# A change to a kernel

A Trainium2 kernel in raw Bass. Each change is traced through the code before it is run; then its result is given, and at the end why.

## The inputs

From the reference program:

~~~python
D_MODEL = 1024
BATCH = 1
SEQ = 1024
DEPTH = 1
DEC_BATCH = 8
DEC_SEQ = 1
PAST_LEN = 2048
PAGE_SIZE = 128
MIX_W = D_MODEL
ATTN_W = MIX_W // 2
POOL_W = MIX_W - ATTN_W
HEAD_DIM = 64
N_HEADS = ATTN_W // (2 * HEAD_DIM)
V_DIM = 2 * HEAD_DIM
IN_COLS = 3 * ATTN_W + POOL_W
POOL_WINDOWS = (2, 4, 8, 16)
N_POOL_GROUPS = len(POOL_WINDOWS)
POOL_GW = POOL_W // N_POOL_GROUPS
POOL_BUF = max(POOL_WINDOWS) - 1
ROPE_THETA = 10000.0
Q_BLOCK = 128
N_EXPERTS = 64
TOP_K = 8
N_EXPERT_GROUPS = 8
TOPK_GROUPS = 4
EXPERT_DIM = 256
SHARED_DIM = 256
ROUTED_SCALE = 2.5
MOE_BLOCK = 128
EPS = 1e-6
kernel_name = "hybrid_diffattn_pool_moe_step"
~~~

The reference program's inputs, by name, type and shape:

~~~text
x_prompt: float32 [1, 1024, 1024]
x_sample: float32 [8, 1, 1024]
c_prompt: float32 [1, 1024]
c_sample: float32 [8, 1024]
cache_k: float32 [1, 160, 128, 4, 128]
cache_v: float32 [1, 160, 128, 4, 128]
state_pool: float32 [1, 8, 15, 512]
page_table: int32 [8, 16]
ada_w: float32 [1, 1024, 6144]
ada_b: float32 [1, 6144]
pre_mix_g: float32 [1, 1024]
post_mix_g: float32 [1, 1024]
pre_ffn_g: float32 [1, 1024]
post_ffn_g: float32 [1, 1024]
w_in: float32 [1, 1024, 2048]
w_out: float32 [1, 1024, 1024]
lambda_q1: float32 [1, 64]
lambda_k1: float32 [1, 64]
lambda_q2: float32 [1, 64]
lambda_k2: float32 [1, 64]
subln_g: float32 [1, 128]
pool_w: float32 [1, 4, 128, 128]
pool_scale: float32 [1, 512]
router_w: float32 [1, 1024, 64]
router_bias: float32 [1, 64]
expert_w_gate: float32 [1, 64, 1024, 256]
expert_w_up: float32 [1, 64, 1024, 256]
expert_w_down: float32 [1, 64, 256, 1024]
shared_w_gate: float32 [1, 1024, 256]
shared_w_up: float32 [1, 1024, 256]
shared_w_down: float32 [1, 256, 1024]
~~~

## The kernel

This version passes the check below. Parts that the changes do not touch are left out, as marked.

~~~python
import math
from contextlib import ExitStack, contextmanager
import numpy as np
import concourse.bass as bass
from concourse import mybir
F32 = mybir.dt.float32
F32R = mybir.dt.float32r
I32 = mybir.dt.int32
U32 = mybir.dt.uint32
ALU = mybir.AluOpType
ACT = mybir.ActivationFunctionType
AX_X = mybir.AxisListType.X
RED = bass.bass_isa.ReduceOp
P = 128
D = 1024
KC = D // P
SEQ = 1024
NT = SEQ // P
# ... lines 19 to 39 left out
NTOK = SEQ + NS
# ... lines 41 to 49 left out
MODS = 6
# ... lines 51 to 65 left out
    half = HD // 2
# ... lines 67 to 118 left out
        self.eng, self.sem, self.base, self.n = eng, sem, 0, 0
# ... lines 120 to 133 left out
def build(nc, ins, outs):
    (x_prompt, x_sample, c_prompt, c_sample, cache_k, cache_v, state_pool, page_table, ada_w, ada_b,
# ... lines 136 to 140 left out
    with ctx:
        ctx.enter_context(nc.allow_non_contiguous_dma(reason="small tables"))
        base = nc.sbuf_base + (-nc.sbuf_base) % 64
        def place(name, kb, shape, dt=F32):
            return nc.alloc_sbuf_tensor_at(name, shape, dt, offset=base + int(kb * 1024))
        used = []
        def sem(name, keep=False):
            s = nc.alloc_semaphore(name)
            if not keep:
                used.append(s)
            return s
# ... lines 152 to 157 left out
        ps = ctx.enter_context(nc.psum_tensor("ps", [P, 8, 512], F32))
# ... lines 159 to 163 left out
        x1_d = dram("x1_d", (NTOK, D))
        h2_d = dram("h2_d", (NTOK, D))
# ... lines 166 to 175 left out
        mods = place("mods", 17, [P, MODS, D])
# ... lines 177 to 181 left out
        B1, A1, G1, B2, A2, G2 = range(MODS)
# ... lines 183 to 198 left out
        gain_of = {A1: (pre_mix_g, 1.0), G1: (post_mix_g, 0.0), A2: (pre_ffn_g, 1.0), G2: (post_ffn_g, 0.0)}
# ... lines 200 to 235 left out
        x_in = [sem(f"x_in{j}") for j in range(2)]
# ... lines 237 to 265 left out
        with nc.Block() as block:
            @block.sync
            def _(sp):
# ... lines 269 to 272 left out
                def load_x(n):
                    src = x_prompt[0][(n - 1) * P:n * P, :] if n else x_sample.rearrange("b s d -> (b s) d")
                    wait(sp, h_made, max(n - 1, 2) if n >= 2 else 0)
                    sp.dma_start(xb[n % 2][0:P if n else NS, :], src).then_inc(x_in[n % 2], 16)
# ... lines 277 to 310 left out
                load_x(1)
                load_ada(2)
                load_ada(3)
                load_x(0)
# ... lines 315 to 324 left out
                load_x(2)
# ... lines 326 to 340 left out
                load_x(3)
                for n in range(1, NT + 1):
                    load_keys(read_by(n - 1) + (4 if n > 1 else 0), read_by(n - 1) + AHEAD + 4 if n > 1 else 4)
                    if n + 3 <= NT:
                        load_x(n + 3)
# ... lines 346 to 353 left out
                    if n == 6:
                        sp.wait_ge(mod_out, 64 * (MODS - 2))
                        sp.dma_start(mods[:, 2:, :].rearrange("p m d -> p (m d)"), mod_d[NS, 2 * D:].partition_broadcast(P)
# ... lines 357 to 374 left out
            def _(act):
# ... lines 376 to 404 left out
                def ada_copy(n, bank):
# ... lines 406 to 411 left out
                    act.activation(ae[:, n % 2, :], ps[0:AROWS, bank, 0:P], ACT.Copy).then_inc(ada_here, 1)
# ... lines 413 to 443 left out
                for m in (A1, B1):
                    act.activation(mods[:, m, :], ps[:, 2 * m:2 * m + 2, :].rearrange("p b n -> p (b n)"), ACT.Copy
# ... lines 446 to 469 left out
            def _(pe):
                def ada(n, bank, col):
                    pe.wait_ge(ada_in[ada_buf(n)], 16 * (ada_turn(n) + 1))
                    for k in range(KC):
                        for g in range(4):
                            m = pe.matmul(ps[32 * g:32 * g + NS + 1, bank, col:col + P], cT[:, k, 0:NS + 1],
                                          adaw[ada_buf(n)][:, k, g * P:(g + 1) * P], start=(k == 0), stop=(k == KC - 1))
                    m.then_inc(ada_mm, 1)
                def spread(m, row, rows, bank, done):
                    pe.wait_ge(folded, m + 1)
                    for j in range(2):
                        for g in range(4):
                            last = pe.matmul(ps[0:rows, bank + j, g * P:(g + 1) * P],
# ... lines 483 to 505 left out
                def project(n, bank, col, free, done=None):
# ... lines 507 to 509 left out
                    for k in range(KC):
                        m = pe.matmul(ps[:, bank, :], hT[:, k, :], w_in_sb[:, k, col * AW:(col + 1) * AW],
# ... lines 512 to 603 left out
            def _(dve):
# ... lines 605 to 621 left out
                def squares(n, rows):
                    a = 4 * (n % 2)
                    x = xb[n % 2][0:rows, :]
                    dve.wait_ge(x_in[n % 2], 16 * (n // 2 + 1))
# ... lines 626 to 711 left out
                modulate(1, P, mods[:, A1, :], mods[:, B1, :])
# ... lines 713 to 717 left out
                modulate(2, P, mods[:, A1, :], mods[:, B1, :])
# ... lines 719 to 727 left out
                for n in range(1, NT + 1):
                    if 1 < n < NT:
                        modulate(n + 1, P, mods[:, A1, :], mods[:, B1, :])
# ... lines 731 to 733 left out
                    key_sums(read_by(n - 1), early_end)
                    if n == 1:
                        pooled(0, NS)
                    rope(n, P)
                    if 2 <= n <= 5:
                        fold(n)
                    key_sums(early_end, read_by(n))
                    pooled(n, P)
        free_semaphores()
        NI = NT * NH
        V_RING, V_FIRST, V_STEP = 7, 3, 11
        W_STEPS = 4
        def pages_of(s):
            return range(max(0, (s - V_FIRST) * V_STEP), max(0, min(NS * NPG, (s - V_FIRST + 1) * V_STEP)))
        def closed_in(s):
            return [p // NPG for p in pages_of(s) if p % NPG == NPG - 1]
        dead = at["cos"][0] * 4 / 1024
        h2T = place("h2T", dead, [P, KC, P])
        q_h = [place(f"q_h{j}", dead + 4 + 2 * j, [P, NH, P]) for j in range(2)]
        junk = place("junk", dead + 8, [P, 512])
        junk_o = place("junk_o", 15.25, [P, P])
        msr = place("msr", dead + 10, [P, KC, NS])
        msh = place("msh", dead + 10.25, [P, KC, NS], F32R)
        assert dead + 10.5 <= at["iota_e"][0] * 4 / 1024
        msl = place("msl", 14.125, [P, KC, NS], F32R)
        h2Ts = place("h2Ts", 14.125, [P, KC, NS])
        t3 = place("t3", 17, [P, D])
        m_sb = place("m_sb", 21, [P, D])
        ex2 = [[place(f"ex2_{j}{m}", 73 + 8 * j + 4 * m, [P, SEQ]) for m in range(2)] for j in range(2)]
        wtsT = [place(f"wtsT{j}", 89 + 4 * j, [P, NT, P]) for j in range(2)]
        wtmp = place("wtmp", 94.5, [P, NS, NPG + 1, NH])
        vring = [place(f"vring{j}", 97 + 2 * j, [P, AW]) for j in range(V_RING)]
        vsn = place("vsn", 111, [NS, AW])
        lg = place("lg", 113, [P, NT + 1, NE])
        rw = place("rw", 115.25, [P, KC, NE])
        wV = place("wV", 117.25, [P, NS, NPG + 1, NH])
        o_h = place("o_h", 119.5, [P, NH, P])
        mixp = place("mixp", 121.5, [P, NH, P])
        mix_hi = place("mix_hi", 123.5, [P, KC, P], F32R)
        mix_lo = place("mix_lo", 127.5, [P, KC, P], F32R)
        x1b = place("x1b", 131.5, [P, D])
        VROWS = 32 * 3 + NH
        dec = place("dec", 135.5, [VROWS, AW])
        dm = place("dm", 137.5, [P, 4, NS * HM])
        s2 = [place(f"s2{j}", 138.5 + 0.03125 * j, [P, 8]) for j in range(4)]
        so = place("so", 138.625, [P, 12])
        s3 = place("s3", 138.6875, [P, 12])
        sS = place("sS", 138.75, [NS * NH, 12])
        w_raw = place("w_raw", 139, [P, KC, D])
# ... lines 783 to 788 stand in the diff
        mS = place("mS", 101, [NS, D])
        xS = place("xS", 105, [NS, D])
        gS = place("gS", 109, [NS, D])
        s_gu = place("s_gu", 41, [P, 2, KC * F])
        s_dn = place("s_dn", 57, [P, FC, D])
        rbias = place("rbias", 207.125, [P, NE])
        sw_in, rb_in = sem("sw_in", keep=True), sem("rb_in", keep=True)
        w_here = [sem(f"w_here{j}") for j in range(2)]
        w_hi_made, w_lo_made = sem("w_hi_made"), sem("w_lo_made")
        rw_in, vsn_in = sem("rw_in"), sem("vsn_in")
        q_in = [sem(f"attn_q_in{j}") for j in range(2)]
        v_in = [sem(f"v_in{j}") for j in range(V_RING)]
        v_used, dec_mm, dec_here, dec_out = sem("v_used"), sem("dec_mm"), sem("dec_here"), sem("dec_out")
        dmax, gmax, sc_sub, sc_exp, dsum, gsum, wv_made, dve2 = (
            sem("dmax"), sem("gmax"), sem("sc_sub"), sem("sc_exp"), sem("dsum"), sem("gsum"), sem("wv_made"), sem("dve2"))
        s_done = [sem(f"s_done{m}") for m in range(2)]
        nmax_here = [sem(f"nmax_here{m}") for m in range(2)]
        exp_done = [sem(f"exp_done{m}") for m in range(2)]
        w_made, wt_tr, wt_here, pv_done, o_here, o_sq, o_scaled, oT_tr = (
            sem("w_made"), sem("wt_tr"), sem("wt_here"), sem("pv_done"), sem("o_here"), sem("o_sq"), sem("o_scaled"), sem("oT_tr"))
        mixp_in, hi_pool, lo_pool, hi_att, lo_att = (
            sem("mixp_in"), sem("hi_pool"), sem("lo_pool"), sem("hi_att"), sem("lo_att"))
        m_mm, m_here, ss_m, t_made, x_in, x1_made, ss_x, t2_made, h2_made = (
            sem("m_mm"), sem("m_here"), sem("ss_m"), sem("t_made"), sem("attn_x_in"), sem("x1_made"), sem("ss_x"), sem("t2_made"),
            sem("h2_made"))
        h2_tr, h2T_here, r_mm, lg_here = sem("h2_tr"), sem("h2T_here"), sem("r_mm"), sem("lg_here")
        x1_out, h2_out, h2T_out, v_out = sem("x1_out"), sem("h2_out"), sem("h2T_out"), sem("attn_v_out")
        lg_zero = sem("lg_zero")
        o_root, m_root, x_root, m_bias, x_bias, samp_sq, samp_root = (
            sem("o_root"), sem("m_root"), sem("x_root"), sem("m_bias"), sem("x_bias"), sem("samp_sq"), sem("samp_root"))
        od_in, od_made, od_tr, od_here, mpS_in, msh_made, msl_made = (
            sem("od_in"), sem("od_made"), sem("od_tr"), sem("od_here"), sem("mpS_in"), sem("msh_made"), sem("msl_made"))
        mS_mm, mS_here, aS_in, gS_in, bS_in, xS_in, tS_made, x1S_made, h2S_made = (
            sem("mS_mm"), sem("mS_here"), sem("aS_in"), sem("gS_in"), sem("bS_in"), sem("xS_in"), sem("tS_made"),
            sem("x1S_made"), sem("h2S_made"))
        h2S_tr, h2S_here, rS_mm, lgS_here, samp_out = (
            sem("h2S_tr"), sem("h2S_here"), sem("rS_mm"), sem("lgS_here"), sem("samp_out"))
        with nc.Block() as block:
            @block.sync
            def _(sp):
                def load_q(i):
                    if i >= 2:
                        sp.wait_ge(s_done[0], NH * (i - 1))
                        sp.wait_ge(s_done[1], NH * (i - 1))
                    sp.dma_start(q_h[i % 2][:, :, :], qT_d[:, :, i * P:(i + 1) * P].rearrange("h p t -> p h t")
                                 ).then_inc(q_in[i % 2], 16)
                def load_pooled(i):
                    if i:
# ... lines 837 to 852 stand in the diff
                def load_values(p):
                    page = sp.value_load(tbl[0:1, p:p + 1], min_val=0, max_val=cache_v.shape[1] - 1)
                    vals, = addressed(sp, cv[bass.ds(page, 1)].rearrange("o p d -> p (o d)"))
                    if p >= V_RING:
                        sp.wait_ge(v_used, p - V_RING + 1)
                    sp.dma_start(vring[p % V_RING][:, :], vals).then_inc(v_in[p % V_RING], 16)
                load_q(0)
                wv = w_out[0].rearrange("(c p) n -> p c n", p=P)
                for j in range(2):
                    sp.dma_start(w_raw[:, 4 * j:4 * j + 4, :], wv[:, 4 * j:4 * j + 4, :]).then_inc(w_here[j], 16)
                load_q(1)
                load_pooled(0)
                load_x(0)
                sp.dma_start(vsn[:, :], samp_d[:, 2, :]).then_inc(vsn_in, 16)
                sp.dma_start(rw[:, :, :], router_w[0].rearrange("(p k) e -> p k e", k=KC)).then_inc(rw_in, 16)
                for p in range(V_RING):
                    load_values(p)
                for s in range(NI):
                    i, k = s // NH, s % NH
                    for p in pages_of(s):
                        if p + V_RING < NS * NPG:
                            load_values(p + V_RING)
                    if s == 15:
                        sp.dma_start(v_prompt[0, 0].rearrange("(n p) h d -> p n (h d)", p=P), v_all[:, :, :]).then_inc(v_out, 16)
                        sp.wait_ge(dec_out, 16 * NS)
                        for seq in range(NS):
                            sp.dma_start(od_part[seq * NH:(seq + 1) * NH, :, :],
                                         dec_d[seq].rearrange("(q r) (g d) -> (r g) q d", q=4, g=NH)[0:NH * NH:NH + 1, :, :]
                                         ).then_inc(od_in, 16)
                        sp.dma_start(msr[:, NH:, :], mix_d[0, :, NH:, 0:NS]).then_inc(mpS_in, 16)
                        sp.dma_start(xS[:, :], x_sample.rearrange("b s d -> (b s) d")).then_inc(xS_in, 16)
                        sp.dma_start(gS[:, :], mod_d[0:NS, G1 * D:(G1 + 1) * D]).then_inc(gS_in, 16)
                        sp.dma_start(aS[:, :], mod_d[0:NS, A2 * D:(A2 + 1) * D]).then_inc(aS_in, 16)
                    if k == 0 and i >= 1:
                        if i + 1 < NT:
                            load_q(i + 1)
                        load_pooled(i)
                        if i >= 4:
                            store_h2T(i - 4)
                        if i >= 3:
                            load_x(i - 2)
                    if k == 1 and i >= 3:
                        store_h2(i - 3)
                    if k == 2 and i >= 2:
                        store_x1(i - 2)
                    if s == 29:
                        sp.wait_ge(tS_made, 1)
                        sp.dma_start(gS[:, :], mod_d[0:NS, B2 * D:(B2 + 1) * D]).then_inc(bS_in, 16)
                        sp.wait_ge(x1S_made, 1)
                        sp.dma_start(x1_d[SEQ:NTOK, :], xS[:, :]).then_inc(samp_out, 16)
                store_h2T(NT - 4)
                load_x(NT - 2)
                sp.dma_start(rbias[:, :], router_bias[0].partition_broadcast(P)).then_inc(rb_in, 16)
                for m in range(2):
# ... lines 907 to 912 stand in the diff
                store_h2(NT - 3)
                sp.wait_ge(h2S_made, 1)
# ... lines 915 to 921 stand in the diff
                store_h2T(NT - 2)
                store_x1(NT - 1)
                store_h2(NT - 1)
                store_h2T(NT - 1)
# ... lines 926 to 932 stand in the diff
                def bias_m(i):
                    pool.wait_ge(ss_m, 2 * i + 2)
                    pool.tensor_scalar(s3[:, 2:3], s3[:, 1:2], 1.0 / D, EPS, ALU.mult, ALU.add).then_inc(m_bias, 1)
                def bias_x(i):
                    pool.wait_ge(ss_x, 2 * i + 2)
                    pool.tensor_scalar(s3[:, 6:7], s3[:, 5:6], 1.0 / D, EPS, ALU.mult, ALU.add).then_inc(x_bias, 1)
                pool.wait_ge(dmax, 1)
                pool.partition_all_reduce(dm[:, 1, :], dm[:, 0, :], P, RED.max).then_inc(gmax, 1)
                pool.wait_ge(dsum, 1)
                pool.partition_all_reduce(dm[:, 3, :], dm[:, 2, :], P, RED.add).then_inc(gsum, 1)
                for i in range(1, NT):
                    bias_m(i - 1)
                    if i >= 2:
                        bias_x(i - 2)
                bias_x(NT - 2)
                bias_m(NT - 1)
                bias_x(NT - 1)
            @block.scalar
            def _(act):
                def exponentials(s):
                    i = s // NH
                    for m in range(2):
                        act.wait_ge(nmax_here[m], s + 1)
                        if s >= 2:
                            act.wait_ge(wt_tr, s - 1)
                        act.activation(ex2[s % 2][m][:, 0:(i + 1) * P],
                                       ps[:, 2 * m:2 * m + 2, :].rearrange("p b t -> p (b t)")[:, 0:(i + 1) * P], ACT.Exp,
                                       bias=s2[s % 4][:, m:m + 1], accum_out=s2[s % 4][:, 2 + m:3 + m]).then_inc(exp_done[m], 1)
                def turned(s):
                    i = s // NH
                    act.wait_ge(wt_tr, s + 1)
                    if s >= 2:
                        act.wait_ge(pv_done, s - 1)
                    act.activation(wtsT[s % 2][:, 0:i + 1, :], ps[:, 4:6, :].rearrange("p b (k t) -> p (b k) t", t=P)[:, 0:i + 1],
                                   ACT.Copy).then_inc(wt_here, 1)
                def square_o(s):
                    i, h = s // NH, s % NH
                    act.wait_ge(o_here, s + 1)
                    if s:
                        act.wait_ge(o_sq, s)
                    act.activation(junk_o[:, :], o_h[:, h, :], ACT.Square, accum_out=so[:, h:h + 1]).then_inc(o_sq, 1)
                def root_o(i):
                    act.wait_ge(o_sq, NH * i + NH)
                    act.activation(so[:, NH:2 * NH], so[:, 0:NH], ACT.Sqrt, bias=c("eps"), scale=1.0 / P).then_inc(o_root, 1)
                def root_m(i):
                    act.wait_ge(m_bias, i + 1)
                    act.activation(s3[:, 3:4], s3[:, 0:1], ACT.Sqrt, bias=s3[:, 2:3], scale=1.0 / D).then_inc(m_root, 1)
                def root_x(i):
                    act.wait_ge(x_bias, i + 1)
                    act.activation(s3[:, 7:8], s3[:, 4:5], ACT.Sqrt, bias=s3[:, 6:7], scale=1.0 / D).then_inc(x_root, 1)
                def round_pooled(i):
                    act.wait_ge(mixp_in, 16 * i + 16)
                    if i:
                        act.wait_ge(m_mm, 2 * i)
                    act.activation(mix_hi[:, NH:, :], mixp[:, :, :], ACT.Copy).then_inc(hi_pool, 1)
                def round_attended(i):
                    act.wait_ge(oT_tr, i + 1)
                    act.activation(mix_hi[:, 0:NH, :], ps[:, 4, :].rearrange("p (h t) -> p h t", t=P), ACT.Copy,
                                   scale=subln[:, 0:1]).then_inc(hi_att, 1)
                def evict_m(i, half):
                    act.wait_ge(m_mm, 2 * i + half + 1)
                    if i:
                        act.wait_ge(t_made, i)
                    cols = slice(512 * half, 512 * half + 512)
                    act.activation(m_sb[:, cols], ps[:, 7, :], ACT.Copy).then_inc(m_here, 1)
                    act.wait_ge(m_here, 2 * i + half + 1)
                    if half:
                        act.wait_ge(ss_m, 2 * i + 1)
                    elif i >= 2:
                        act.wait_ge(ss_x, 2 * (i - 1))
                    act.activation(junk[:, :], m_sb[:, cols], ACT.Square, accum_out=s3[:, half:half + 1]).then_inc(ss_m, 1)
                def square_x1(i):
                    act.wait_ge(x1_made, i + 1)
                    act.wait_ge(ss_m, 2 * min(i + 2, NT - 1) if i < NT - 1 else 2 * NT)
# ... lines 1007 to 1013 stand in the diff
                    if i and half == 0:
                        act.wait_ge(r_mm, i)
                        act.wait_ge(h2T_out, 16 * i)
                    act.activation(h2T[:, 4 * half:4 * half + 4, :], ps[:, bank, :].rearrange("p (k t) -> p k t", t=P), ACT.Copy
                                   ).then_inc(h2T_here, 1)
                def logits(i):
                    act.wait_ge(r_mm, i + 1)
                    act.activation(lg[:, i + 1, :], ps[:, 7, 0:NE], ACT.Copy).then_inc(lg_here, 1)
                def decoded(seq):
                    act.wait_ge(dec_mm, seq + 1)
                    if seq:
                        act.wait_ge(dec_out, 16 * seq)
                    act.activation(dec[:, :], ps[0:VROWS, 5 - 2 * (seq % 2), :], ACT.Copy).then_inc(dec_here, 1)
                    act.wait_ge(dec_here, seq + 1)
                    act.dma_start(dec_d[seq, 0:VROWS, :], dec[:, :]).then_inc(dec_out, 16)
                def evict_mS(half):
                    act.wait_ge(mS_mm, half + 1)
                    act.activation(mS[:, 512 * half:512 * half + 512], ps[0:NS, 7, :], ACT.Copy).then_inc(mS_here, 1)
                exponentials(0)
                for s in range(NI):
                    i, k = s // NH, s % NH
                    if k == 0 and i in (6, 7):
                        evict_mS(i - 6)
                    if s:
                        square_o(s - 1)
                    if k == 1 and i >= 1:
                        round_attended(i - 1)
                    if k == 0 and i >= 4:
                        logits(i - 4)
                    if k == 3 and i >= 3:
                        evict_h2T(i - 3, 0, 7)
                    turned(s)
                    if s + 1 < NI:
                        exponentials(s + 1)
                    if s == 0:
                        act.wait_ge(sc_sub, 1)
                        scf = sc.rearrange("p s g c -> p (s g c)")
                        act.activation(scf, scf, ACT.Exp).then_inc(sc_exp, 1)
                    if s < W_STEPS:
                        for c8 in (2 * s, 2 * s + 1):
                            act.wait_ge(w_here[c8 // 4], 16)
                            act.activation(w_hi[:, c8, :], w_raw[:, c8, :], ACT.Copy).then_inc(w_hi_made, 1)
                    for seq in closed_in(s):
                        decoded(seq)
                    if k == 0 and i >= 1:
                        root_o(i - 1)
                        if i >= 2:
                            root_m(i - 2)
# ... lines 1062 to 1084 left out
                square_o(NI - 1)
# ... lines 1086 to 1098 left out
                for half in range(2):
# ... lines 1100 to 1102 left out
                    act.activation(junk[:, :], ps[:, half, :], ACT.Square, accum_out=s3[:, half:half + 1]).then_inc(ss_m, 1)
# ... lines 1104 to 1118 left out
            def _(pe):
                def scores(s):
# ... lines 1121 to 1123 left out
                    if s == NI // 2:
# ... lines 1125 to 1137 left out
                def values(p):
                    seq, g = p // NPG, p % NPG
                    bank = 5 - 2 * (seq % 2)
                    if p == 0:
                        pe.wait_ge(wv_made, 1)
                        pe.wait_ge(vsn_in, 16)
                    if g == 0 and seq >= 2:
                        pe.wait_ge(dec_here, seq - 1)
                    pe.wait_ge(v_in[p % V_RING], 16 * (p // V_RING) + 16)
                    part = ps[32 * (g % 4):32 * (g % 4) + NH, bank, :]
                    pe.matmul(part, wV[:, seq, g, :], vring[p % V_RING][:, :], start=(g < 4),
                              stop=(g >= NPG - 3)).then_inc(v_used, 1)
                    if g == NPG - 1:
                        pe.matmul(ps[0:NH, bank, :], wV[0:NS, seq, NPG, :], vsn[:, :], start=False, stop=True).then_inc(dec_mm, 1)
                def turn(s):
                    i = s // NH
                    pe.wait_ge(w_made, s + 1)
                    if s:
                        pe.wait_ge(wt_here, s)
                    if s % NH == 1 and i:
                        pe.wait_ge(lo_att, i)
                    for j in range(i + 1):
                        last = pe.transpose(ps[:, 4 + j // 4, (j % 4) * P:(j % 4 + 1) * P], ex2[s % 2][0][:, j * P:(j + 1) * P], ident)
                    last.then_inc(wt_tr, 1)
                def product(s):
                    i, h = s // NH, s % NH
                    pe.wait_ge(wt_here, s + 1)
                    if s:
                        pe.wait_ge(o_here, s)
                    for j in range(i + 1):
                        last = pe.matmul(ps[:, 6, 0:P], wtsT[s % 2][:, j, :], v_all[:, j, h * P:(h + 1) * P],
                                         start=(j == 0), stop=(j == i))
                    last.then_inc(pv_done, 1)
                def turn_o(i):
                    pe.wait_ge(o_scaled, i + 1)
                    for h in range(NH):
                        last = pe.transpose(ps[:, 4, h * P:(h + 1) * P], o_h[:, h, :], ident)
                    last.then_inc(oT_tr, 1)
                def out_pooled(i, half, bank):
                    pe.wait_ge(lo_pool, i + 1)
                    out_part(mix_hi, mix_lo, P, half, bank, range(NH, KC), True)
                def out_attended(i, half, bank):
                    pe.wait_ge(lo_att, i + 1)
                    out_part(mix_hi, mix_lo, P, half, bank, range(NH), False).then_inc(m_mm, 1)
                def out_part(hi, lo, rows, half, bank, ks, first):
                    cols = slice(512 * half, 512 * half + 512)
                    for n, k in enumerate(ks):
                        for m, w in ((hi, w_hi), (hi, w_lo), (lo, w_hi)):
                            last = pe.matmul(ps[0:rows, bank, :], m[:, k, 0:rows], w[:, k, cols],
                                             start=(first and n == 0 and m is hi and w is w_hi),
                                             stop=((len(ks) == KC or not first) and n == len(ks) - 1 and m is lo))
                    return last
# ... lines 1190 to 1196 stand in the diff
                    pe.wait_ge(h2T_here, 2 * i + 2)
                    for k in range(KC):
                        last = pe.matmul(ps[:, 7, 0:NE], h2T[:, k, :], rw[:, k, :], start=(k == 0), stop=(k == KC - 1))
                    last.then_inc(r_mm, 1)
                def out_samples(half):
                    out_part(msh, msl, NS, half, 7, range(KC), True).then_inc(mS_mm, 1)
                scores(0)
                for s in range(NI):
                    i, k = s // NH, s % NH
                    if s + 1 < NI:
                        scores(s + 1)
                    pages = list(pages_of(s))
                    for p in pages[0:4]:
                        values(p)
                    if k == 0 and i >= 4:
                        if i == 4:
                            pe.wait_ge(rw_in, 16)
                        if i == 5:
                            pe.wait_ge(od_here, 1)
                        if i >= 6:
                            pe.wait_ge(mS_here, i - 5)
                        router(i - 4)
                    if k == 2 and i >= 1:
                        pe.wait_ge(m_here, 2 * (i - 1) + 1)
                        out_pooled(i - 1, 1, 7)
                    if k == 3 and i >= 3:
                        pe.wait_ge(m_here, 2 * i)
                        turn_h2(i - 3, 0, 7)
                    turn(s)
                    for p in pages[4:8]:
                        values(p)
                    if k == 0 and i >= 1:
                        if i == 1:
                            pe.wait_ge(w_lo_made, KC)
                        else:
                            pe.wait_ge(m_here, 2 * (i - 1))
                        if i >= 4:
                            pe.wait_ge(lg_here, i - 3)
                        out_pooled(i - 1, 0, 7)
                    if k == 1 and i >= 1:
                        out_attended(i - 1, 0, 7)
                    if k == 2 and i >= 1:
                        out_attended(i - 1, 1, 7)
                    if k == 3 and i >= 3:
                        pe.wait_ge(h2T_here, 2 * (i - 3) + 1)
                        turn_h2(i - 3, 1, 7)
                    product(s)
                    for p in pages[8:]:
# ... lines 1245 to 1276 left out
                pe.wait_ge(o_here, NI)
# ... lines 1278 to 1285 left out
                router(NT - 1)
            @block.vector
            def _(dve):
                own = Own(dve, dve2)
                def maxima(s):
                    i = s // NH
                    for m in range(2):
                        dve.wait_ge(s_done[m], s + 1)
                        dve.tensor_reduce(s2[s % 4][:, m:m + 1],
                                          ps[:, 2 * m:2 * m + 2, :].rearrange("p b t -> p (b t)")[:, 0:(i + 1) * P], AX_X,
                                          ALU.max, negate=True).then_inc(nmax_here[m], 1)
                def combine(s):
                    st_, n = s2[s % 4], (s // NH + 1) * P
                    for m in range(2):
                        dve.wait_ge(exp_done[m], s + 1)
                    own(dve.reciprocal(st_[:, 4:6], st_[:, 2:4]))
                    own.wait()
                    own(dve.scalar_tensor_tensor(out=st_[:, 6:7], in0=st_[:, 2:3], scalar=neglam[:, 0:1], in1=st_[:, 5:6],
                                                 op0=ALU.mult, op1=ALU.mult))
                    own.wait()
                    dve.scalar_tensor_tensor(out=ex2[s % 2][0][:, 0:n], in0=ex2[s % 2][1][:, 0:n], scalar=st_[:, 6:7],
                                             in1=ex2[s % 2][0][:, 0:n], op0=ALU.mult, op1=ALU.add).then_inc(w_made, 1)
                def o_copy(s):
                    i, h = s // NH, s % NH
                    dve.wait_ge(pv_done, s + 1)
                    if h == 0 and i:
                        dve.wait_ge(oT_tr, i)
                    dve.tensor_scalar(o_h[:, h, :], ps[:, 6, 0:P], s2[s % 4][:, 4:5], None, ALU.mult).then_inc(o_here, 1)
                def o_norm(i):
                    r = so[:, 2 * NH:3 * NH]
                    dve.wait_ge(o_root, i + 1)
                    own(dve.reciprocal(r, so[:, NH:2 * NH]))
                    own.wait()
                    dve.tensor_tensor(o_h[:, :, :], o_h[:, :, :], r.unsqueeze(2).to_broadcast([P, NH, P]), ALU.mult
                                      ).then_inc(o_scaled, 1)
                def rest_attended(i):
                    dve.wait_ge(hi_att, i + 1)
                    dve.scalar_tensor_tensor(out=mix_lo[:, 0:NH, :], in0=ps[:, 4, :].rearrange("p (h t) -> p h t", t=P),
                                             scalar=subln[:, 0:1], in1=mix_hi[:, 0:NH, :].bitcast(F32), op0=ALU.mult,
                                             op1=ALU.subtract).then_inc(lo_att, 1)
                def rest_pooled(i):
                    dve.wait_ge(hi_pool, i + 1)
                    dve.tensor_tensor(mix_lo[:, NH:, :], mixp[:, :, :], mix_hi[:, NH:, :].bitcast(F32), ALU.subtract
                                      ).then_inc(lo_pool, 1)
                def first_norm(i, m):
                    dve.wait_ge(m_root, i + 1)
                    own(dve.reciprocal(s3[:, 8:9], s3[:, 3:4]))
                    own.wait()
                    dve.scalar_tensor_tensor(out=t3[:, :], in0=m, scalar=s3[:, 8:9], in1=mods[:, G1, :], op0=ALU.mult, op1=ALU.mult
# ... lines 1335 to 1354 stand in the diff
                    dve.wait_ge(gsum, 1)
                    own(dve.reciprocal(dm[:, 0, :], dm[:, 3, :]))
                    own.wait()
                    r = dm[:, 0, :].rearrange("p (s h m) -> p s h m", s=NS, m=2)
                    own(dve.tensor_scalar(r[:, :, :, 1], r[:, :, :, 1], neglam[:, 0:1], None, ALU.mult))
                    own.wait()
                    e = sc.rearrange("p s g (h m) -> p s g h m", m=2)
                    own(dve.tensor_tensor(wV[:, :, :, :], e[:, :, :, :, 0],
                                          r[:, :, :, 0].unsqueeze(2).to_broadcast([P, NS, NPG + 1, NH]), ALU.mult))
                    own(dve.tensor_tensor(wtmp[:, :, :, :], e[:, :, :, :, 1],
                                          r[:, :, :, 1].unsqueeze(2).to_broadcast([P, NS, NPG + 1, NH]), ALU.mult))
                    own.wait()
                    dve.tensor_tensor(wV[:, :, :, :], wV[:, :, :, :], wtmp[:, :, :, :], ALU.add).then_inc(wv_made, 1)
                def samples_attended():
                    dve.wait_ge(od_in, 16 * NS)
                    own(dve.tensor_tensor(od_part[:, 0:2, :], od_part[:, 0:2, :], od_part[:, 2:4, :], ALU.add))
                    own.wait()
                    own(dve.tensor_tensor(od[:, 0, :], od_part[:, 0, :], od_part[:, 1, :], ALU.add))
                    own.wait()
                    dve.scalar_tensor_tensor(out=od[:, 1, :], in0=od[:, 0, :], scalar=1.0, in1=od[:, 0, :], op0=ALU.mult,
                                             op1=ALU.mult, accum_out=sS[:, 0:1]).then_inc(samp_sq, 1)
                def samples_scaled():
                    dve.wait_ge(samp_root, 1)
                    own(dve.reciprocal(sS[:, 6:7], sS[:, 1:2]))
                    own.wait()
                    dve.tensor_scalar(od[:, 1, :], od[:, 0, :], sS[:, 6:7], None, ALU.mult).then_inc(od_made, 1)
                def samples_squared():
                    dve.wait_ge(mS_here, 2)
                    dve.scalar_tensor_tensor(out=t3[0:NS, :], in0=mS[:, :], scalar=1.0, in1=mS[:, :], op0=ALU.mult, op1=ALU.mult,
                                             accum_out=sS[0:NS, 2:3]).then_inc(samp_sq, 1)
                def samples_first():
                    dve.wait_ge(samp_root, 2)
                    own(dve.reciprocal(sS[0:NS, 7:8], sS[0:NS, 3:4]))
                    own.wait()
                    dve.wait_ge(gS_in, 16)
                    dve.scalar_tensor_tensor(out=mS[:, :], in0=mS[:, :], scalar=sS[0:NS, 7:8], in1=gS[:, :], op0=ALU.mult,
                                             op1=ALU.mult).then_inc(tS_made, 1)
                    dve.wait_ge(tS_made, 1)
                    dve.wait_ge(xS_in, 16)
                    dve.tensor_tensor(xS[:, :], mS[:, :], xS[:, :], ALU.add).then_inc(x1S_made, 1)
                    dve.wait_ge(x1S_made, 1)
                    dve.scalar_tensor_tensor(out=mS[:, :], in0=xS[:, :], scalar=1.0, in1=xS[:, :], op0=ALU.mult, op1=ALU.mult,
                                             accum_out=sS[0:NS, 4:5]).then_inc(samp_sq, 1)
                def samples_second():
                    dve.wait_ge(samp_root, 3)
                    own(dve.reciprocal(sS[0:NS, 8:9], sS[0:NS, 5:6]))
                    own.wait()
                    dve.wait_ge(aS_in, 16)
                    own(dve.scalar_tensor_tensor(out=mS[:, :], in0=xS[:, :], scalar=sS[0:NS, 8:9], in1=aS[:, :], op0=ALU.mult,
# ... lines 1404 to 1410 left out
                for s in range(NI):
# ... lines 1412 to 1421 left out
                    if s + 1 < NI:
# ... lines 1423 to 1460 left out
                o_copy(NI - 1)
# ... lines 1462 to 1788 left out
            own(dve.tensor_scalar(cols_of[:, 2, :], c("before", NE)[:, 0:NE], over, float(P), ALU.mult, ALU.mult))
# ... lines 1790 to 1946 left out
        def experts_pool(pool):
# ... lines 1948 to 1950 left out
            def gather_rows(b):
# ... lines 1952 to 1954 left out
                pool.indirect_dma_start(out=xg[b % 2][0:rows, :], out_offset=None, in_=h2_d[:, :],
# ... lines 1956 to 2099 left out
        def experts_pe(pe):
            def turn_x(b):
# ... lines 2102 to 2104 left out
                elif b:
# ... lines 2106 to 2110 left out
            def gate_up_heavy(p, ch):
# ... lines 2112 to 2116 left out
                for h, bank in enumerate((gate_bank(p), 5 - gate_bank(p))):
# ... lines 2118 to 2121 left out
                    for k in range(KC):
# ... lines 2123 to 2126 left out
                        if k < KC - 1:
                            pe.matmul(ps[:, bank, 0:2 * cap], wh, x[:, k, :, :].rearrange("p a t -> p (a t)"),
                                      start=(k == 0), stop=False)
                            pe.matmul(ps[:, bank, 0:cap], wl, x[:, k, 0, :], start=False, stop=False)
                        else:
                            pe.matmul(ps[:, bank, 0:cap], wl, x[:, k, 0, :], start=False, stop=False)
                            last = pe.matmul(ps[:, bank, 0:2 * cap], wh, x[:, k, :, :].rearrange("p a t -> p (a t)"),
# ... lines 2134 to 2190 left out
        def experts_dve(dve):
# ... lines 2192 to 2202 left out
            def add_halves(p, ch):
# ... lines 2204 to 2207 left out
                elif p:
# ... lines 2209 to 2222 left out
            def gated_light(p):
                bank = ps[:, light_bank(p), :]
                dve.wait_ge(sg_here, p + 1)
                own(dve.tensor_tensor(sg_l[:, :], sg_l[:, :], bank[:, 0:F], ALU.mult))
# ... lines 2227 to 2229 left out
                dve.tensor_tensor(hb_l[:, :], sg_l[:, :], bank[:, F:2 * F], ALU.mult).then_inc(hb_made, 1)
# ... lines 2231 to 2294 left out
        def overflow_pool(pool):
            pool.sem_inc(o_x_tr, 1)
            pool.wait_ge(dn_mm, MAIN)
            with blocks_over(pool) as o:
# ... lines 2299 to 2302 left out
                pool.indirect_dma_start(out=xo[:, :], out_offset=None, in_=h2_d[:, :],
# ... lines 2304 to 2388 left out
        def finish_sp(sp):
# ... lines 2390 to 2399 left out
            def load_input(q):
                at_row, rows = rows_at(SEQ_T[q])
                sp.dma_start(x1_5[SEQ_T[q]][0:rows, :], x1_d[at_row:at_row + rows, :]).then_inc(x1_in[q], 16)
# ... lines 2403 to 2422 left out
        def finish_act(act):
# ... lines 2424 to 2435 left out
            def norm(q):
# ... lines 2437 to 2442 left out
                act.activation(junk6[0:rows, :], a0[q % A0][0:rows, :], ACT.Square, accum_out=s6[q % 2][0:rows, 0:1]
# ... lines 2444 to 2455 left out
            for q, t in enumerate(SEQ_T):
                if t not in SH:
                    hidden_of(SEQ_T[q + 1])
                elif q and SEQ_T[q - 1] in SH:
# ... lines 2460 to 2494 left out
        def finish_dve(dve):
            own = Own(dve, dve6)
            def hidden(t):
                u = t - NWIN
                bank = ps[:, u % 2, :]
                dve.wait_ge(sg6_here, u + 1)
                own(dve.tensor_tensor(sg6[u % 2][:, :], sg6[u % 2][:, :], bank[:, 0:F], ALU.mult))
# ... lines 2502 to 2504 left out
                dve.tensor_tensor(h6[u % 2][:, :], sg6[u % 2][:, :], bank[:, F:2 * F], ALU.mult).then_inc(h6_made, 1)
            def total(q):
# ... lines 2507 to 2523 left out
                dve.tensor_tensor(a1[q % A1][0:rows, :], y, mods[:, G2, :] if t else g2s[:, :], ALU.mult).then_inc(weighted, 1)
# ... lines 2525 to 2575 left out
_INS = ["x_prompt", "x_sample", "c_prompt", "c_sample", "cache_k", "cache_v", "state_pool", "page_table", "ada_w",
# ... lines 2577 to 2595 left out
~~~

## The check

Each version is built for the chip and then run in the instruction-level simulator with its race detector on. The run must end, and the outputs must be finite and agree with the reference within bounds. A version can fail by a data race, a semaphore race, a deadlock, NaN or inf, wrong values, a read of memory that it has not written, or a refusal by the build. The simulator fills memory that was never written with NaN and refuses most reads of bytes that still belong to an earlier tile.

## Change 1, to the kernel above

~~~diff
--- before.py
+++ after.py
@@ -783,6 +783,13 @@
         w_lo = place("w_lo", 139, [P, KC, D], F32R)
         w_hi = place("w_hi", 171, [P, KC, D], F32R)
         h2b = place("h2b", 203, [P, D])
+        x_last_in, h2_late_out = sem("x_last_in"), sem("h2_late_out")
+        x1_last = place("x1_last", 89, [P, D])
+        h2_late = place("h2_late", 73, [P, D])
+        def x1_at(i):
+            return x1_last if i == NT - 1 else x1b
+        def h2_at(i):
+            return h2_late if i == NT - 2 else h2b
         od_part = place("od_part", 101, [NS * NH, 4, P])
         od = place("od", 103, [NS * NH, 2, P])
         aS = place("aS", 97, [NS, D])
@@ -837,16 +844,18 @@
                         sp.wait_ge(lo_pool, i)
                     sp.dma_start(mixp[:, :, :], mix_d[i + 1, :, NH:, :]).then_inc(mixp_in, 16)
                 def load_x(i):
-                    if i:
+                    if i == NT - 1:
+                        sp.wait_ge(pv_done, NI - 1)
+                    elif i:
                         sp.wait_ge(t2_made, i)
                         sp.wait_ge(x1_out, 16 * i)
-                    sp.dma_start(x1b[:, :], x_prompt[0][i * P:(i + 1) * P, :]).then_inc(x_in, 16)
+                    sp.dma_start(x1_at(i)[:, :], x_prompt[0][i * P:(i + 1) * P, :]).then_inc(x_last_in if i == NT - 1 else x_in, 16)
                 def store_x1(i):
                     sp.wait_ge(x1_made, i + 1)
-                    sp.dma_start(x1_d[i * P:(i + 1) * P, :], x1b[:, :]).then_inc(x1_out, 16)
+                    sp.dma_start(x1_d[i * P:(i + 1) * P, :], x1_at(i)[:, :]).then_inc(x1_out, 16)
                 def store_h2(i):
                     sp.wait_ge(h2_made, i + 1)
-                    sp.dma_start(h2_d[i * P:(i + 1) * P, :], h2b[:, :]).then_inc(h2_out, 16)
+                    sp.dma_start(h2_d[i * P:(i + 1) * P, :], h2_at(i)[:, :]).then_inc(h2_late_out if i == NT - 2 else h2_out, 16)
                 def store_h2T(i):
                     sp.wait_ge(h2T_here, 2 * i + 2)
                     sp.dma_start(h2T_d[i + 1].rearrange("p (k t) -> p k t", k=KC), h2T[:, :, :]).then_inc(h2T_out, 16)
@@ -907,6 +916,7 @@
                     sp.wait_ge(s_done[m], NI)
                 for h, w in enumerate((sw_gate, sw_up)):
                     sp.dma_start(s_gu[:, h, :], w[0].rearrange("(p k) f -> p (k f)", k=KC)).then_inc(sw_in, 16)
+                load_x(NT - 1)
                 sp.wait_ge(pv_done, NI)
                 sp.wait_ge(v_out, 16)
                 sp.dma_start(s_dn[:, :, :], sw_down[0].rearrange("(p c) n -> p c n", c=FC)).then_inc(sw_in, 16)
@@ -915,7 +925,6 @@
                 sp.dma_start(h2_d[SEQ:NTOK, :], mS[:, :]).then_inc(samp_out, 16)
                 store_x1(NT - 2)
                 store_h2T(NT - 3)
-                load_x(NT - 1)
                 store_h2(NT - 2)
                 sp.wait_ge(h2S_here, 1)
                 sp.dma_start(h2T_d[0].rearrange("p (k t) -> p k t", k=KC)[:, :, 0:NS], h2Ts[:, :, :]).then_inc(samp_out, 16)
@@ -926,7 +935,8 @@
                 sp.wait_ge(samp_out, 48)
                 sp.wait_ge(v_out, 16)
                 sp.wait_ge(x1_out, 16 * NT)
-                sp.wait_ge(h2_out, 16 * NT)
+                sp.wait_ge(h2_out, 16 * (NT - 1))
+                sp.wait_ge(h2_late_out, 16)
                 sp.wait_ge(h2T_out, 16 * NT)
             @block.gpsimd
             def _(pool):
@@ -1007,7 +1017,7 @@
                     for half in range(2):
                         if half:
                             act.wait_ge(ss_x, 2 * i + 1)
-                        act.activation(junk[:, :], x1b[:, 512 * half:512 * half + 512], ACT.Square,
+                        act.activation(junk[:, :], x1_at(i)[:, 512 * half:512 * half + 512], ACT.Square,
                                        accum_out=s3[:, 4 + half:5 + half]).then_inc(ss_x, 1)
                 def evict_h2T(i, half, bank):
                     act.wait_ge(h2_tr, 2 * i + half + 1)
@@ -1190,7 +1200,7 @@
                 def turn_h2(i, half, bank):
                     pe.wait_ge(h2_made, i + 1)
                     for k in range(4 * half, 4 * half + 4):
-                        last = pe.transpose(ps[:, bank, (k % 4) * P:(k % 4 + 1) * P], h2b.rearrange("t (p k) -> t k p", k=KC)[:, k, :],
+                        last = pe.transpose(ps[:, bank, (k % 4) * P:(k % 4 + 1) * P], h2_at(i).rearrange("t (p k) -> t k p", k=KC)[:, k, :],
                                             ident)
                     last.then_inc(h2_tr, 1)
                 def router(i):
@@ -1335,20 +1345,25 @@
                                              ).then_inc(t_made, 1)
                 def residual(i):
                     dve.wait_ge(t_made, i + 1)
-                    dve.wait_ge(x_in, 16 * i + 16)
-                    dve.tensor_tensor(x1b[:, :], t3[:, :], x1b[:, :], ALU.add).then_inc(x1_made, 1)
+                    if i == NT - 1:
+                        dve.wait_ge(x_last_in, 16)
+                    else:
+                        dve.wait_ge(x_in, 16 * i + 16)
+                    dve.tensor_tensor(x1_at(i)[:, :], t3[:, :], x1_at(i)[:, :], ALU.add).then_inc(x1_made, 1)
                 def second_norm(i):
                     dve.wait_ge(x_root, i + 1)
                     own(dve.reciprocal(s3[:, 9:10], s3[:, 7:8]))
                     own.wait()
-                    dve.scalar_tensor_tensor(out=t3[:, :], in0=x1b[:, :], scalar=s3[:, 9:10], in1=mods[:, A2, :], op0=ALU.mult,
+                    dve.scalar_tensor_tensor(out=t3[:, :], in0=x1_at(i)[:, :], scalar=s3[:, 9:10], in1=mods[:, A2, :], op0=ALU.mult,
                                              op1=ALU.mult).then_inc(t2_made, 1)
                 def shifted(i):
                     dve.wait_ge(t2_made, i + 1)
-                    if i:
-                        dve.wait_ge(h2_out, 16 * i)
-                        dve.wait_ge(h2_tr, 2 * i)
-                    dve.tensor_tensor(h2b[:, :], t3[:, :], mods[:, B2, :], ALU.add).then_inc(h2_made, 1)
+                    if i == NT - 2:
+                        dve.wait_ge(wt_tr, NI - 1)
+                    elif i:
+                        dve.wait_ge(h2_out, 16 * (i if i < NT - 1 else NT - 2))
+                        dve.wait_ge(h2_tr, 2 * (i if i < NT - 1 else NT - 2))
+                    dve.tensor_tensor(h2_at(i)[:, :], t3[:, :], mods[:, B2, :], ALU.add).then_inc(h2_made, 1)
                 dmv = dm.rearrange("p a (s c) -> p a s c", s=NS)
                 by_page = sc.rearrange("p s g c -> p s c g")
                 def decode_weights():
~~~

### Trace

1. The diff, hunk by hunk.
   - Placements: `x1_last` at 89 KiB and `h2_late` at 73 KiB, each [P, 1024] fp32 (4 KiB), plus semaphores `x_last_in` and `h2_late_out`, and selectors `x1_at`, `h2_at`.
   - `load_x`: tile 7 waits `pv_done` 31, goes to `x1_last` and increments `x_last_in`.
   - `store_x1`, `store_h2`: selected buffers. Tile 6 of h2 counts on `h2_late_out`.
   - `load_x(NT - 1)` moves ahead of the `pv_done` NI wait; its old call is removed.
   - Final waits: `h2_out` 112 and `h2_late_out` 16.
   - `square_x1`, `turn_h2`: selected buffers.
   - `residual`, `second_norm`, `shifted`: selected buffers and new waits.

2. Which live buffers lie under the two placements? `ex2[j][m]` sits at `73 + 8 * j + 4 * m`, so 73 to 77 KiB is `ex2[0][0]`. `wtsT[j]` sits at `89 + 4 * j` with 8*128*4 = 4096 bytes, so 89 to 93 KiB is `wtsT[0]`. Both new tensors are exactly 4096 bytes per partition. They do not reach `ex2[0][1]` at 77 or `wtsT[1]` at 93. No space is added.

3. Is `wtsT[0]` dead when the x load starts? Head s uses `wtsT[s % 2]`, with s from 0 to 31. The last even head is 30. `turned(30)` writes it and increments `wt_here` to 31; `product(30)` waits `wt_here` 31, reads it and brings `pv_done` to 31. `load_x(7)` does `sp.wait_ge(pv_done, NI - 1)`, which is 31. Head 31 may still be running, but it uses `wtsT[1]`. The increment is on the last matmul, and the Trainium skill's TensorE page states that matmuls complete in program order, so the one increment covers all eight reads. This access is ordered.

4. Is `ex2[0][0]` dead when `shifted(6)` writes `h2_late`? The ACT write `exponentials(30)` precedes `combine(30)` through `exp_done` 31. `combine(30)` reads and rewrites it, then increments `w_made` to 31. `turn(30)` waits for that, transposes it, and brings `wt_tr` to 31. `shifted(6)` has `dve.wait_ge(wt_tr, NI - 1)`, again 31. `exponentials(31)` writes `ex2[1]`, and `turn(31)` reads `ex2[1][0]`. Nothing printed touches 73 to 77 KiB later in this block.

5. Could that `wt_tr` wait deadlock, given that the DVE schedule's tail is partly left out? Tile 6 needs `out_attended(6, 1, 7)`, which PE issues at s = 30 (i = 7, k = 2) after `turn(30)`. Hence any `m_root(7)`, and with it `first_norm(6)` and `shifted(6)`, already depends on work behind `turn(30)`. The wait is met by something upstream, so it adds no cycle.

6. Does the moved load block SP? It now stands after the `s_done` NI waits and before `sp.wait_ge(pv_done, NI)`. The value 31 is reached before 32, which SP awaited there anyway. `load_x(6)` comes earlier in the queue and needs `t2_made` 6 and `x1_out` 96, with `store_x1(5)` issued at s = 30. SP gains no new kind of dependency.

7. x load counts: tiles 0 to 6 increment `x_in` to 112, and residual i waits 16*i+16, so tile 0 waits 16, tile 3 waits 64 and tile 6 waits 112. Tile 7 waits `x_last_in` 16, its only increment. The destination is filled with rows 896 to 1023 before `residual(7)` reads it, under the same name. Store, squares and second norm for tile 7 all use `x1_at(7)`.

8. `x1_out` now can have `store_x1(6)` and `store_x1(7)` in flight together, because the old `load_x(7)` wait at 112 is gone. Can a wait be met by the wrong one? The last intermediate wait is `load_x(6)` at 96, passed before either is issued. The only later wait is 128, the total of all eight. No partial threshold is left to confuse.

9. h2 counts: tiles 0 to 5 bring `h2_out` to 96; tile 6 uses `h2_late_out`; tile 7 brings `h2_out` to 112. `shifted(1)` waits 16, `shifted(5)` waits 80. `shifted(7)` waits 16*(7-1) = 96 and `h2_tr` 12. Those cover the DMA read and both transpose halves of tile 5, the last user of `h2b`. `turn_h2(6)` reads `h2_late` instead, so `h2_tr` 14 is not needed. Final waits are 112 and 16, all eight stores. At 96 no other `h2_out` increment can be in flight, since `store_h2(7)` needs `h2_made` 8.

10. What else did the removed chain `x_in` 128 after `t2_made` 7 protect? Candidates are `t3` and the `s3` columns. In the old code `residual(7)` needed `t2_made` 7, so `second_norm(6)` must precede it in the DVE stream or the old kernel would have hung. `second_norm(6)` awaited `x_root` 7, and its `own.wait()` finishes the reciprocal that reads `s3[:, 7:8]`. Therefore `x1_made` 8, and later `square_x1(7)`, `bias_x(7)` and `root_x(7)`, follow those uses of columns 4 to 7.

11. For `t3`, `shifted(6)` reads it and `first_norm(7)` writes it afterwards, both on DVE. The new code alters neither call's place. `shifted(6)` still waits `t2_made` 7. The old `h2_out` and `h2_tr` waits it loses guarded `h2b`, which it no longer writes. PSUM reuse in `turn_h2(6)` gained nothing from `h2_tr` 12, since that count comes from PE itself.

12. `x1b` after tile 6: `store_x1(6)`, `square_x1(6)` and `second_norm(6)` read it, and no printed line overwrites it afterwards. That hazard is reduced. The tail calls of DVE, ACT and PE are left out; the printed helper functions carry the selection for every tile.

13. Operands: new tensors are SBUF fp32 with full 128 partitions, used by DMA, ACT, DVE and as an fp32 transpose input, just as `x1b` and `h2b` are. The new semaphores are drawn through `sem(...)` and enter `used`, and both are waited on at their total. The two names stay within the 256 on the core, of which some are reserved, as roughly a hundred are named in this phase.

14. Weighing: no fault was found. The riskiest new access is the DVE write of `h2_late` over `ex2[0][0]`, closed by `dve.wait_ge(wt_tr, NI - 1)`. Next is the DMA into `wtsT[0]`, closed by `sp.wait_ge(pv_done, NI - 1)`. Residual risk lies in left-out tail lines. The forecast is that the version passes.

Verdict before the run: it passes the check (chance of passing: 88 in 100).

### Result

The version passed the check.

## Why change 1 passed

A near version failed with a semaphore race:

~~~text
SemaphoreRace: DVE (I-9777) waits for semaphore $152 attn_x_in >= 112, which can be met by SP (I-6692) (incremented it to 112) and also by SP (I-6699) (incremented it to 128): on hardware the wait may pass after either.
~~~

From that version to this one:

~~~diff
--- before.py
+++ after.py
@@ -784,4 +784,5 @@
         w_hi = place("w_hi", 171, [P, KC, D], F32R)
         h2b = place("h2b", 203, [P, D])
+        x_last_in, h2_late_out = sem("x_last_in"), sem("h2_late_out")
         x1_last = place("x1_last", 89, [P, D])
         h2_late = place("h2_late", 73, [P, D])
@@ -849,5 +850,5 @@
                         sp.wait_ge(t2_made, i)
                         sp.wait_ge(x1_out, 16 * i)
-                    sp.dma_start(x1_at(i)[:, :], x_prompt[0][i * P:(i + 1) * P, :]).then_inc(x_in, 16)
+                    sp.dma_start(x1_at(i)[:, :], x_prompt[0][i * P:(i + 1) * P, :]).then_inc(x_last_in if i == NT - 1 else x_in, 16)
                 def store_x1(i):
                     sp.wait_ge(x1_made, i + 1)
@@ -855,5 +856,5 @@
                 def store_h2(i):
                     sp.wait_ge(h2_made, i + 1)
-                    sp.dma_start(h2_d[i * P:(i + 1) * P, :], h2_at(i)[:, :]).then_inc(h2_out, 16)
+                    sp.dma_start(h2_d[i * P:(i + 1) * P, :], h2_at(i)[:, :]).then_inc(h2_late_out if i == NT - 2 else h2_out, 16)
                 def store_h2T(i):
                     sp.wait_ge(h2T_here, 2 * i + 2)
@@ -935,5 +936,6 @@
                 sp.wait_ge(v_out, 16)
                 sp.wait_ge(x1_out, 16 * NT)
-                sp.wait_ge(h2_out, 16 * NT)
+                sp.wait_ge(h2_out, 16 * (NT - 1))
+                sp.wait_ge(h2_late_out, 16)
                 sp.wait_ge(h2T_out, 16 * NT)
             @block.gpsimd
@@ -1344,5 +1346,8 @@
                 def residual(i):
                     dve.wait_ge(t_made, i + 1)
-                    dve.wait_ge(x_in, 16 * i + 16)
+                    if i == NT - 1:
+                        dve.wait_ge(x_last_in, 16)
+                    else:
+                        dve.wait_ge(x_in, 16 * i + 16)
                     dve.tensor_tensor(x1_at(i)[:, :], t3[:, :], x1_at(i)[:, :], ALU.add).then_inc(x1_made, 1)
                 def second_norm(i):
~~~

Moving `load_x(NT - 1)` forward replaces its `t2_made` and `x1_out` waits with `sp.wait_ge(pv_done, NI - 1)`. The old wait `t2_made` 7 held load 7 until tile 6's residual had consumed its input. In the new code, loads 6 and 7 can be in flight together.

If both incremented `x_in`, `residual(6)`, which waits for 16*6 + 16 = 112, could be satisfied by either. The near version's message says so: `attn_x_in >= 112` can be met by SP (I-6692) or SP (I-6699). By the counts these are the loads of tiles 6 and 7: the seventh increment of 16 gives 112 and the eighth gives 128. The rule comes from the message. The DMA skill page gives the chip's reason: two DMAs in flight on one semaphore can fill each other's count.

`.then_inc(x_last_in if i == NT - 1 else x_in, 16)` and `dve.wait_ge(x_last_in, 16)` remove this. Only load 6 can bring `x_in` to 112, and it is issued after `t2_made` 6, hence after `residual(5)`.

The early load's memory is safe as well. `pv_done` 31 means `product(30)`, the last reader of `wtsT[0]`, has finished, while head 31 uses `wtsT[1]`. For `h2_late`, `wt_tr` 31 closes the last read of `ex2[0][0]`. The simulator pass supports these orders but does not prove the chip run, which was not run.

The trace in hindsight. The forecast was right. Step 7 decided the semaphore risk: `x_in` ends at 112 and `x_last_in` has one increment of 16. It gave the counts but did not say that loads 6 and 7 can overlap, or that one shared semaphore would make the wait for 112 ambiguous. Steps 8 and 9 applied that test to `x1_out` and `h2_out`. Steps 3 and 4 closed the memory reuse, with both thresholds recounted as 31.

Steps 5, 12 and 14 leaned on unprinted tail calls. Step 13's semaphore limit rested on a partial count: 96 are named in this phase with the two new ones, and other phases were not counted. The result settles the doubts about the tail, deadlock and build in the simulator.

To carry over. When a DMA load is moved ahead of the wait that kept it behind its predecessor's consumer, check whether both loads increment one semaphore while a consumer waits for the earlier count; a separate buffer does not separate their completions.
